# A change to a kernel

A Trainium2 kernel in Tile. Each change is traced through the code before it is run; then its result is given, and at the end why.

## The inputs

From the reference program:

~~~python
D_MODEL = 1024
BATCH = 1
SEQ = 512
DEPTH = 1
CTX_LEN = 256
GRID_W = 64
N_MIXERS = 3
LAYER_TYPES = tuple(i % N_MIXERS for i in range(DEPTH))
N_ATTN = LAYER_TYPES.count(0)
N_S5 = LAYER_TYPES.count(1)
N_HG = LAYER_TYPES.count(2)
DA_HEADS = 8
DA_HEAD_DIM = 64
DA_V_DIM = 2 * DA_HEAD_DIM
Q_BLOCK = 128
ROPE_THETA = 10000.0
S5_GROUP = 16
S5_GROUPS = D_MODEL // S5_GROUP
S5_STATE = 64
HG_HEADS = 8
HG_KEY = D_MODEL // HG_HEADS
HG_VAL = D_MODEL // HG_HEADS
HG_CHUNK = 32
PEER_HEADS = 8
PEER_NKEYS = 128
PEER_EXPERTS = PEER_NKEYS * PEER_NKEYS
PEER_QDIM = 256
PEER_TOPK = 16
PEER_BLOCK = 128
LN_EPS = 1e-5
RMS_EPS = 1e-6
DN_ALPHA = (2 * DEPTH) ** 0.25
DN_BETA = (8 * DEPTH) ** -0.25
kernel_name = "hybrid_diffattn_s5_hgrn2_peer_dit"
F32 = jnp.float32
~~~

The reference program's inputs, by name, type and shape:

~~~text
x: float32 [1, 512, 1024]
c: float32 [1, 1024]
ctx: float32 [1, 256, 1024]
c_ctx: float32 [1024]
ada_w: float32 [1, 1024, 6144]
ada_b: float32 [1, 6144]
ln_g: float32 [1, 2, 1024]
ln_b: float32 [1, 2, 1024]
da_w_in: float32 [1, 1024, 3072]
da_w_out: float32 [1, 1024, 1024]
da_lam_q: float32 [1, 2, 64]
da_lam_k: float32 [1, 2, 64]
da_subln: float32 [1, 128]
s5_lam_re: float32 [0, 2, 64, 64]
s5_lam_im: float32 [0, 2, 64, 64]
s5_log_dt: float32 [0, 2, 64]
s5_b_re: float32 [0, 2, 64, 64, 16]
s5_b_im: float32 [0, 2, 64, 64, 16]
s5_c_re: float32 [0, 2, 64, 16, 64]
s5_c_im: float32 [0, 2, 64, 16, 64]
s5_d: float32 [0, 1024]
s5_w_glu: float32 [0, 1024, 2048]
hg_w_in: float32 [0, 1024, 5120]
hg_w_out: float32 [0, 1024, 1024]
hg_norm: float32 [0, 1024]
hg_lb: float32 [1, 1024]
peer_wq: float32 [1, 1024, 2048]
peer_keys: float32 [1, 2, 128, 128]
peer_u: float32 [1, 16384, 1024]
peer_v: float32 [1, 16384, 1024]
~~~

## The kernel

This version passes the check below. Parts that the changes do not touch are left out, as marked.

~~~python
import math
from contextlib import ExitStack
import numpy as np
import concourse.bass as bass
import concourse.tile as tile
from concourse import mybir
F32 = mybir.dt.float32
FR = mybir.dt.float32r
BF = mybir.dt.bfloat16
HF = mybir.dt.float16
I32 = mybir.dt.int32
U32 = mybir.dt.uint32
AF = mybir.ActivationFunctionType
OP = mybir.AluOpType
AX = mybir.AxisListType
PSUM = bass.MemoryType.PSUM
D = 1024
T = 512
C = 256
S = T + C
KB = D // 128
H = 8
NT = T // 128
E = 16384
TK = 16
DT = 3
TD = DT * 128
SPILL = 48
WITH_CHOICE = {DT: (10, 0), 0: (11, 3), 1: (14, 3), 2: (9, 3)}
WITH_GATES = (2, 2)
HOLD = 3
CH = 16
OB = (2, 1, 2, 2)
GA = 1
GS = 2.0 ** 15
AHEAD = 6
TM = 5
# ... lines 38 to 44 stand in the diff
ADA_FROM = 0.55
ALPHA = 2.0 ** 0.25
LAM_INIT = 0.8 - 0.6 * math.exp(0.0)
def timed(units, start, length=1.0):
    total = max(sum(u[0] for u in units), 1e-9)
    out, done = [], 0.0
    for u in units:
        out.append((start + length * (done + 0.5 * u[0]) / total, u))
        done += u[0]
    return out
def interleave(*streams):
    at = [0] * len(streams)
    late = None
    while True:
        left = [i for i, s in enumerate(streams) if at[i] < len(s)]
        if not left:
            break
        i = min(left, key=lambda i: streams[i][at[i]][0])
        u = streams[i][at[i]][1]
        emit, after = u[1:3]
        if late and len(u) > 3:
            late()
            late = None
        if emit:
            emit()
        if late:
            late()
        late = after
        at[i] += 1
    if late:
        late()
class Pinned:
    def __init__(self, net, engine):
        self.net, self.engine = net, engine
    def __getattr__(self, name):
        def call(*args, **kwargs):
            ins = getattr(self.engine, name)(*args, **kwargs)
            self.net.pin(ins, ins)
            return ins
        return call
class Net:
    def __init__(self, tc, a, out, dump=None, stop=None):
        self.tc, self.nc, self.a, self.out = tc, tc.nc, a, out
        self.dump = dump or {}
        self.stop = stop
    def build(self):
        with ExitStack() as es:
            self.es = es
            tc = self.tc
            self.cp = es.enter_context(tc.tile_pool(name="cp", bufs=1))
            self.pinned = {}
            self.V = Pinned(self, self.nc.vector)
            self.A = Pinned(self, self.nc.scalar)
            self.T = Pinned(self, self.nc.tensor)
            self.P = Pinned(self, self.nc.gpsimd)
            self.consts()
            for phase in (self.attention, self.mix, self.peer):
                phase()
                if self.stop == phase.__name__ or self.stop == "route" and phase == self.peer:
                    break
            if self.stop == "attention":
                self.wh.release()
                self.wpool.release()
                self.onpool.release()
            if self.stop == "mix":
                self.u2p.release()
    def debug(self, name, ap):
        if name in self.dump:
            self.nc.sync.dma_start(self.dump[name], ap)
    def hi_lo(self, hi, lo, src, lo_engine=None, hi_engine=None):
        nc = self.nc
        (hi_engine or nc.scalar).activation(hi, src, AF.Copy)
        return (lo_engine or nc.vector).tensor_tensor(lo, src, hi.bitcast(F32), op=OP.subtract)
    def mm3(self, out, pairs, first=True, last=True):
        nc = self.nc
        n = len(pairs)
        for i, (lh, ll, rh, rl) in enumerate(pairs):
            ins = nc.tensor.matmul(out, lh, rh, start=first and i == 0, stop=False)
            begun = begun if i else ins
            nc.tensor.matmul(out, lh, rl, start=False, stop=False)
# ... lines 125 to 131 left out
    def consts(self):
# ... lines 133 to 143 left out
        self.modc = cp.tile([128, 32], F32, name="modc")
# ... lines 145 to 148 left out
    def attention(self):
        nc, a, tc = self.nc, self.a, self.tc
        self.dram = self.es.enter_context(tc.tile_pool(name="dram", bufs=1, space=bass.MemoryType.DRAM))
        op = self.onpool = tc.alloc_tile_pool(name="on", bufs=1, side="right")
# ... lines 153 to 165 left out
        def load(key):
            for k in range(len(RAW), min(key + 1, 24 + H)):
# ... lines 168 to 171 left out
        def split(key):
            for k in range(len(WU), min(key + 1, 24)):
# ... lines 174 to 178 left out
        self.pw = tc.alloc_tile_pool(name="pw", bufs=1, space=PSUM, reuse_waits="tile")
        qkv_bank = self.long_bank = lambda: self.pw.tile([128, 512], F32, name="qkv", bufs=3)
        FIRST = [(0, T, C), (0, 0, T), (1, 0, T)]
        with tc.tile_pool(name="st", bufs=1) as st, tc.tile_pool(name="stp", bufs=1, space=PSUM) as sp:
# ... lines 183 to 206 left out
            def weights(key):
                load(key)
                self.pin(self.loaded, self.loaded)
            def parted(key):
                hi = wp.tile([128, KB, 128], FR, name="whi", bufs=3)
                lo = wp.tile([128, KB, 128], FR, name="wlo", bufs=3)
                self.hi_lo(hi, lo, RAW[key], V, A)
                WU[key] = (hi, lo)
# ... lines 215 to 246 left out
            def sums(g, *which):
                for i in which:
                    key, lo, m = FIRST[i]
                    if g == 0:
                        BANKS[i] = qkv_bank()
                    hi_, lo_ = WU[key]
                    self.pin(*self.mm3(BANKS[i][:, :m], [(hi_[:, g], lo_[:, g], uh[:, g, lo:lo + m], ul[:, g, lo:lo + m])],
                                       first=g == 0, last=g == KB - 1))
            columns(0)
            tokens(0)
            weights(0)
            columns(1)
            tokens(1)
            weights(1)
            for g in range(2, 4):
                tokens(g)
                columns(g)
            for g in range(KB):
                split_columns(g, 0)
                if g > 0:
                    modulate(g - 1)
                if g > 1:
                    sums(g - 2, 0, 1)
                gains(g, 0)
                if g < 2:
                    keep(8)
                if g == 1:
                    parted(0)
                if g > 1:
                    sums(g - 2, 2)
                split_columns(g, 1)
                if g + 4 < KB:
                    tokens(g + 4)
                    columns(g + 4)
                gains(g, 1)
                if g < 2:
                    keep(16)
                if g > 0:
                    inputs(g - 1)
                if g == 1:
                    parted(1)
            weights(2)
            weights(3)
            SY.dma_start(cosT, a["cosT"])
            SY.dma_start(sinT, a["sinT"])
            modulate(KB - 1)
            sums(KB - 2, 0, 1, 2)
            inputs(KB - 1)
            parted(2)
            sums(KB - 1, 0, 1, 2)
            parted(3)
        ap = es.enter_context(tc.tile_pool(name="ap", bufs=1, reuse_waits="tile"))
        pq = es.enter_context(tc.tile_pool(name="pq", bufs=1, space=PSUM, reuse_waits="tile"))
        sbc = ap.tile([128, D], F32, name="sbc")
        nc.sync.dma_start(sbc, a["c_row"].to_broadcast([128, D]))
        lamt = ap.tile([128, 4, 64], F32, name="sq")
        nc.sync.dma_start(lamt, a["lam"].rearrange("(o a) d -> o a d", o=1).to_broadcast([128, 4, 64]))
        def weigh_second():
            nc.scalar.activation(sbc, sbc, AF.Silu)
            ls = ap.tile([128, 4], F32, name="ls")
            for c in range(2):
                nc.vector.scalar_tensor_tensor(lamt[:, c], lamt[:, c], 1.0, lamt[:, 2 + c], op0=OP.mult, op1=OP.mult,
                                               accum_out=ls[:, c:c + 1])
            nc.scalar.activation(ls[:, 2:4], ls[:, 0:2], AF.Exp)
            nc.vector.tensor_sub(ls[:, 0:1], ls[:, 3:4], ls[:, 2:3])
            nc.vector.tensor_scalar(self.nlam, ls[:, 0:1], -LAM_INIT, None, op0=OP.add)
        self.nlam = self.cp.tile([128, 1], F32, name="nlam")
        KS, QS, VT = {}, {}, {}
        def proj_units(R, name, key, lo, n, parts, pre, after):
            def part(i):
                def go():
                    if i == 0:
                        if pre:
                            pre()
                        split(key)
                        R[name] = qkv_bank()
                    if i == parts - 1:
                        load(key + 3)
                    hi_, lo_ = WU[key]
                    m = KB // parts
                    self.mm3(R[name][:, :n], [(hi_[:, kb], lo_[:, kb], uh[:, kb, lo:lo + n], ul[:, kb, lo:lo + n])
# ... lines 328 to 334 stand in the diff
            return [(cost, part(i), after if i == parts - 1 else None) for i in range(parts)]
        def rope(ps, kf):
            sw = ap.tile([128, T], F32, name="sw")
            for r in range(4):
                nc.scalar.activation(sw[32 * r:32 * r + 32], ps[32 * (r ^ 1):32 * (r ^ 1) + 32], AF.Copy)
            nc.vector.tensor_tensor(kf, ps, cosT, op=OP.mult)
            nc.vector.tensor_tensor(sw, sw, sinT, op=OP.mult)
            return sw
        def qkv_units(h):
# ... lines 344 to 351 stand in the diff
                R["sw"] = rope(R["k"], kf)
            def k_lat_post2():
                kh = R["kh"] = R.get("kh") or ap.tile([128, 2, S], FR, name="kh")
                kf = R["kf"]
                nc.vector.tensor_tensor(kf, kf, R["sw"], op=OP.add)
                self.hi_lo(kh[:, 0, :T], kh[:, 1, :T], kf)
            def k_ctx_part():
                kh = R["kh"] = R.get("kh") or ap.tile([128, 2, S], FR, name="kh")
                self.hi_lo(kh[:, 0, T:], kh[:, 1, T:], R["c"][:, :C])
            def k_ctx_post():
                k_ctx_part()
                k_send()
            def k_send():
                kh = R["kh"]
                for c in range(2):
                    ks = KS[h, c] = ap.tile([128, S], FR, name="ks", bufs=4)
                    for g in range(2):
                        nc.sync.dma_start(ks[64 * g:64 * g + 64].bitcast(F32), kh[64 * c:64 * c + 64, g].bitcast(F32))
            def q_post():
                qf = R["qf"] = ap.tile([128, T], F32, name="kf")
                R["sw"] = rope(R["q"], qf)
            def q_post2():
                qh = ap.tile([128, 2, S], FR, name="kh")
                qf = R["qf"]
                nc.vector.tensor_tensor(qf, qf, R["sw"], op=OP.add)
                nc.scalar.activation(qh[:, 0, :T], qf, AF.Copy, scale=0.125)
                nc.vector.scalar_tensor_tensor(qh[:, 1, :T], qf, 0.125, qh[:, 0, :T].bitcast(F32),
                                               op0=OP.mult, op1=OP.subtract)
                for c in range(2):
                    qs = QS[h, c] = ap.tile([128, 2, T], FR, name="qs", bufs=4)
                    for g in range(2):
                        self.stacked = nc.sync.dma_start(qs[64 * g:64 * g + 64].bitcast(F32),
                                                         qh[64 * c:64 * c + 64, :, :T].bitcast(F32))
            def v_tok(t):
                def go():
                    split(kv[1])
                    if t == 0:
                        for d in range(2):
                            VT[2 * p + d] = ap.tile([128, 2, 6, 128], FR, name="vt", bufs=3)
                    if t % 3 != 1:
                        R["v"] = qkv_bank().rearrange("p (a b) -> p a b", a=2)
                    ps = R["v", t] = R["v"]
                    if t == 5:
                        load(kv[1] + 3)
                    wv = lambda w, kb: w.rearrange("p a b -> p (a b)")[:, (kb % 4) * 256:(kb % 4 + 1) * 256]
                    ts = slice(t * 128, (t + 1) * 128)
                    self.mm3(ps[:, t % 3 % 2], [(uh[:, kb, ts], ul[:, kb, ts], wv(WU[kv[kb // 4]][0], kb), wv(WU[kv[kb // 4]][1], kb))
                                                for kb in range(KB)])
                    if t == 3:
                        split(kv[1] + 1)
                return go
            def v_post(t, n):
                def go():
                    ps = R["v", t]
                    for d in range(2):
                        vt = VT[2 * p + d]
                        self.hi_lo(vt[:, 0, t:t + n], vt[:, 1, t:t + n], ps[:, :n, d * 128:(d + 1) * 128])
                return go
            def vu(t):
                return [(2600, v_tok(t), None), (2600, v_tok(t + 1), v_post(t, 2)), (2600, v_tok(t + 2), v_post(t + 2, 1))]
            def with_post(units, i, post):
                cost, emit, after = units[i]
                units[i] = (cost, emit, lambda: (after and after(), post()))
                return units
            def k_units():
                return (proj_units(R, "k", kk, 0, T, 4, None, k_lat_post)
                        + with_post(proj_units(R, "c", kk, T, C, 2, None, k_ctx_post), 0, k_lat_post2))
            def q_units():
                return proj_units(R, "q", kq, 0, T, 4, None, q_post)
            if h == 0:
                R["c"], R["k"], R["q"] = [BANKS[i] for i in range(3)]
                V0 = with_post(vu(0), 0, q_post2)
                return ([(10, None, x) for x in (k_ctx_part, k_lat_post, k_lat_post2, k_send, q_post)]
# ... lines 425 to 433 stand in the diff
                def go():
                    ps = ST["s", t] = pq.tile([128, 2, S], F32, name="sc")
                    cut = ((0, 512, S), (0, 256, S))
                    for c in range(2):
                        for n0, n1 in zip(cut[c], cut[c][1:]):
                            for v in range(2):
                                nc.tensor.matmul(ps[:, c, n0:n1], QS[h, c][:, v, t * 128:(t + 1) * 128], KS[h, c][:, n0:n1],
                                                 start=v == 0, stop=v == 1)
                return go
            def score_post(t):
                def go():
                    m = ST["m", t] = ap.tile([128, 12], F32, name="m", bufs=4)
                    self.mark = nc.vector.tensor_reduce(m[:, 0:2], ST["s", t], axis=AX.X, op=OP.max, negate=True)
                    for c in range(2):
                        e = ST["e", t, c] = ap.tile([128, S], F32, name=f"e{c}", bufs=2 - c)
                        acc = self.s0[:, t, h:h + 1] if c == 0 else m[:, 3:4]
                        nc.scalar.activation(e, ST["s", t][:, c], AF.Exp, bias=m[:, c:c + 1], scale=1.0, accum_out=acc)
                return go
            def combine(t):
                def go():
                    m, e0, e1 = ST["m", t], ST["e", t, 0], ST["e", t, 1]
                    nc.vector.reciprocal(m[:, 5:6], m[:, 3:4])
                    nc.vector.scalar_tensor_tensor(m[:, 6:7], m[:, 5:6], self.nlam, self.s0[:, t, h:h + 1],
                                                   op0=OP.mult, op1=OP.mult)
                    nc.vector.scalar_tensor_tensor(e0, e1, m[:, 6:7], e0, op0=OP.mult, op1=OP.add)
                return go
            def trans(t, half):
                def go():
                    ps = ST["t", t, half] = pq.tile([128, 3, 128], F32, name="ta", bufs=2)
                    for j in range(3):
                        kb = 3 * half + j
                        nc.tensor.transpose(ps[:, j], ST["e", t, 0][:, kb * 128:(kb + 1) * 128], self.ident)
                return go
            def trans_post(t, half):
                def go():
                    if t % 2 == 0 and half == 0:
                        ST["a", t // 2] = ap.tile([128, 2, 6, 256], FR, name="at", bufs=2)
                    at = ST["a", t // 2]
                    s0 = (t % 2) * 128
                    self.hi_lo(at[:, 0, 3 * half:3 * half + 3, s0:s0 + 128], at[:, 1, 3 * half:3 * half + 3, s0:s0 + 128],
                               ST["t", t, half])
                return go
            def av(q, i):
                def go():
                    if i == 0:
                        ST["o", q] = pq.tile([128, 256], F32, name="ta", bufs=2)
                    at, vt = ST["a", q], VT[h]
                    self.mm3(ST["o", q],
                             [(vt[:, 0, k], vt[:, 1, k], at[:, 0, k], at[:, 1, k]) for k in range(3 * i, 3 * i + 3)],
                             first=i == 0, last=i == 1)
                return go
            def av_post(q):
                def go():
                    qs = slice(256 * q, 256 * q + 256)
                    nc.scalar.activation(self.osc[h][:, qs], ST["o", q], AF.Copy, scale=self.sub02)
                    if q == 0:
                        ST["sq"] = ap.tile([128, T], F32, name="sq")
                    nc.scalar.activation(ST["sq"][:, qs], ST["o", q], AF.Square)
                return go
            def rms():
                ST["ss"] = pq.tile([128, 512], F32, name="ta", bufs=2)
                for t in range(NT):
                    nc.tensor.matmul(ST["ss"][:, t:t + 1], ST["sq"][:, t * 128:(t + 1) * 128], self.ones, start=True, stop=True)
            def rms_post():
                v = ap.tile([128, 3, NT], F32, name="v", bufs=2)
                s0 = self.s0[:, :, h]
                nc.vector.scalar_tensor_tensor(v[:, 0], s0, 1e-6, s0, op0=OP.mult, op1=OP.mult)
                nc.vector.scalar_tensor_tensor(v[:, 0], ST["ss"][:, :NT], 1.0 / 128, v[:, 0], op0=OP.mult, op1=OP.add)
                vi = v.bitcast(I32)
                nc.vector.tensor_scalar(vi[:, 2], vi[:, 0], 1, None, op0=OP.logical_shift_right)
                nc.vector.tensor_scalar(vi[:, 1], vi[:, 2], -1.0, float(0x5f375a00), op0=OP.mult, op1=OP.add)
                for _ in range(3):
                    self.rsqrt_newton(v[:, 1], v[:, 0], v[:, 2])
                ST["r"] = v[:, 1]
            def scale():
                ST["b"] = pq.tile([128, 512], F32, name="ta", bufs=2)
                for t in range(NT):
                    nc.tensor.transpose(ST["b"][:, t * 128:(t + 1) * 128], ST["r"][:, t:t + 1].to_broadcast([128, 128]), self.ident)
            def scale_post():
                nc.vector.tensor_tensor(self.osc[h], self.osc[h], ST["b"], op=OP.mult)
                (waiting.append if self.wh is None else convert)(h)
            out = []
            for t in range(NT):
                out += [(t, score(t), score_post(t)), (t + 0.62, combine(t), None),
                        (t + 1.10, trans(t, 0), trans_post(t, 0)), (t + 1.30, trans(t, 1), trans_post(t, 1))]
            for q in range(2):
                out += [(2 * q + 2.6, av(q, 0), None), (2 * q + 2.7, av(q, 1), av_post(q))]
            out += [(5.2, rms, rms_post), (SCALE if h < H - 1 else 5.5, scale, scale_post)]
            return [(h + 1 + lag - (LAST if h == 7 else 0) + 0.25 * x, (0, e, p, 1)) for x, e, p in sorted(out, key=lambda u: u[0])]
        def ada_units(n0, n1):
            def one(n):
                def go():
                    for k in (n, n + 1):
                        if k < n1 and k not in AW:
                            AW[k] = ap.tile([128, D], F32, name="adw", bufs=2)
                            nc.scalar.dma_start(AW[k], a["ada_b2"][k])
                    ins = nc.vector.scalar_tensor_tensor(AW[n], AW[n], 1.0, sbc, op0=OP.mult, op1=OP.mult,
                                                         accum_out=self.modc[:, n:n + 1])
                    if self.mark:
                        self.behind(ins, self.mark)
                return (1000, None, go)
            return [one(n) for n in range(n0, n1)]
        AW, self.WH, Z = {}, {}, {}
        self.mark = None
        self.wh, waiting = None, []
        def convert(h):
            self.oh[h] = self.wh.tile([128, T], FR, name="oh", bufs=H)
            self.ol[h] = one(FR)
            self.hi_lo(self.oh[h], self.ol[h], self.osc[h])
        def gate():
            nc.vector.tensor_tensor(self.modc, self.modc, self.adab[:, 16:48], op=OP.add)
            self.row(sbc, self.modc, 0, qkv_bank)
            cols = self.cols
            nc.vector.tensor_scalar(cols[:, 2], self.modc[:, 16:24], 1.0, None, op0=OP.add)
            nc.vector.tensor_tensor(cols[:, 0], self.sml[:, 49:57], cols[:, 2], op=OP.mult)
            nc.vector.tensor_tensor(cols[:, 1], self.sml[:, 57:65], cols[:, 2], op=OP.mult)
            nc.vector.tensor_tensor(cols[:, 1], cols[:, 1], self.modc[:, 8:16], op=OP.add)
        def weigh(h):
            load(24 + h)
            w = RAW[24 + h].rearrange("p a b -> p (a b)")
            nc.vector.tensor_tensor(w, w, sbc, op=OP.mult)
        def split_out(h, pool):
            load(24 + h)
            names, bufs = (("whi", "wlo"), 3) if pool is wp else (("wh", "wl"), EARLY - 3)
            hi, lo = [pool.tile([128, KB, 128], FR, name=x, bufs=bufs) for x in names]
            self.hi_lo(hi, lo, RAW[24 + h])
            self.WH[h] = [x.rearrange("p a b -> p (a b)") for x in (hi, lo)]
            load(min(24 + h + 2, 22 + H))
        def end():
            up.release()
            self.wh = tc.alloc_tile_pool(name="wh", bufs=1, side="right", reuse_waits="tile")
            self.z = []
            for t in range(NT):
                self.z.append(self.wh.tile([128, D], F32, name="z", bufs=NT))
                nc.sync.dma_start(self.z[t], a["x"][t * 128:(t + 1) * 128])
        def early(b, h0, h1):
            def go():
                t, n = divmod(b, 2)
                if h0 == 0:
                    Z[b] = qkv_bank()
                self.project(Z[b], t, n, h0, h1, last=EARLY)
            def post():
                t, n = divmod(b, 2)
                z = self.z[t][:, 512 * n:512 * n + 512]
                o = ap.tile([128, 512], F32, name="kf")
                nc.vector.tensor_tensor(o, Z[b], sbc[:, 512 * n:512 * n + 512], op=OP.mult)
                nc.vector.scalar_tensor_tensor(z, z, ALPHA, o, op0=OP.mult, op1=OP.add)
            return (h1 - h0, go, post if h1 == EARLY else None)
        def late(b):
            def go():
                self.begin(*divmod(b, 2))
            return (H - 1 - EARLY, go, None)
        self.PO = {}
        lag = 0.12
        A, B, G = [], [], []
        for h in range(H):
            if h < 6:
                A += timed(qkv_units(h), h)
            B += attn_units(h)
        G += timed(ada_units(0, 32), ADA_FROM, GATES_AT - ADA_FROM)
        G.append((GATES_AT, (0, gate, None)))
        A += timed(qkv_units(6) + qkv_units(7), 6, 1.5)
        A.append((7.5, (0, None, end)))
        first = []
        for h in range(EARLY):
            first += [lambda h=h: split_out(h, wp if h < 3 else self.wh), lambda h=h: h in waiting and convert(h)]
        A += timed([(1, None, f) for f in first], 7.5, READY_FOR)
# ... lines 601 to 607 stand in the diff
            A.append((EARLY_AT + EARLY_FOR, (0, None, lambda h=h: split_out(h, wp))))
        A += [(LATE_AT, late(b)) for b in range(3)]
        B.sort(key=lambda u: u[0])
        interleave(A, B, G)
        es.close()
        self.debug("s0", self.s0)
        self.debug("modc", self.modc)
    def project(self, out, t, n, h0, h1, first=0, last=H):
        ts, ns = slice(t * 128, (t + 1) * 128), slice(n * 512, n * 512 + 512)
        self.mm3(out, [(self.oh[h][:, ts], self.ol[h][:, ts], self.WH[h][0][:, ns], self.WH[h][1][:, ns])
                       for h in range(h0, h1)], first=h0 == first, last=h1 == last)
    def begin(self, t, n):
        self.PO[t, n] = self.long_bank()
        self.project(self.PO[t, n], t, n, EARLY, H - 1, first=EARLY)
    def row(self, dst, cols, f0, bank, act=None, pe=None):
        act, pe = act or self.nc.scalar, pe or self.nc.tensor
        for f in range(KB):
            if f % 4 == 0:
                t = bank()
            pe.transpose(t[:, (f % 4) * 128:(f % 4 + 1) * 128], cols[:, f0 + f:f0 + f + 1].to_broadcast([128, 128]),
                                self.ident)
            if f % 4 == 3:
                act.activation(dst[:, (f - 3) * 128:(f + 1) * 128], t, AF.Copy)
    def norm_stats(self, pool, src, tag):
        nc = self.nc
        st = pool.tile([128, 2, 6], F32, name=tag + "st", bufs=2)
        for i in range(2):
            nc.vector.bn_stats(st[:, i], src[:, 512 * i:512 * i + 512])
        m = pool.tile([128, 8], F32, name=tag + "m", bufs=2)
        nc.vector.bn_aggr(m[:, 0:2], st.rearrange("p a b -> p (a b)"))
        nc.vector.tensor_scalar(m[:, 2:3], m[:, 1:2], 1e-5, None, op0=OP.add)
        nc.scalar.activation(m[:, 3:4], m[:, 2:3], AF.Sqrt)
        nc.vector.reciprocal(m[:, 4:5], m[:, 3:4])
        self.rsqrt_newton(m[:, 4:5], m[:, 2:3], m[:, 5:6])
        nc.vector.scalar_tensor_tensor(m[:, 6:7], m[:, 0:1], -1.0, m[:, 4:5], op0=OP.mult, op1=OP.mult)
        return m[:, 4:5], m[:, 6:7], m[:, 0:1], m[:, 4:5]
    def mix(self):
        nc, a, tc = self.nc, self.a, self.tc
        es = ExitStack()
        self.u2p = tc.alloc_tile_pool(name="u2p", bufs=1, reuse_waits="tile")
        self.u2h = self.u2p.tile([128, KB, T], FR, name="u2h")
        self.u2l = self.u2p.tile([128, KB, T], FR, name="u2l")
        mx = es.enter_context(tc.tile_pool(name="mx", bufs=1, reuse_waits="tile"))
        ps = es.enter_context(tc.tile_pool(name="mps", bufs=1, space=PSUM, reuse_waits="tile"))
        self.nd = self.dram.tile([NT, 128, D], F32, name="nd")
        self.hd = self.dram.tile([NT, 128, D], F32, name="hd")
        self.keys = self.u2p.tile([128, 2, 128], F32, name="keys")
        nc.sync.dma_start(self.keys, a["keysT"])
        self.Q, self.WQ, W, PQ = {}, {}, {}, {}
        for k in range(4):
            raw = self.WQ[k] = self.wh.tile([128, KB, 128], F32, name=("wh", "wl")[k // 2], bufs=2)
            nc.sync.dma_start(raw.rearrange("p a b -> p (a b)"), a["w_q"][k])
        def product(k, t0, t1):
            if t0 == 0:
                PQ[k] = ps.tile([128, 512], F32, name="b", bufs=2)
            (hi, lo), hs = W[k], slice(128 * t0, 128 * t1)
            self.pin(*self.mm3(PQ[k][:, hs], [(hi[:, kb], lo[:, kb], self.u2h[:, kb, hs], self.u2l[:, kb, hs]) for kb in range(KB)]))
        cols, V, A, PE = self.cols, self.V, self.A, self.T
        M, X, U = {}, {}, {}
        def total(t):
            z = self.z[t]
            for n in range(2):
                if (t, n) not in self.PO:
                    self.begin(t, n)
                self.project(self.PO[t, n], t, n, H - 1, H, first=EARLY)
            st = mx.tile([128, 2, 6], F32, name="st", bufs=4)
            m = M[t] = mx.tile([128, 8], F32, name="m", bufs=4)
            for n in range(2):
                ns = slice(512 * n, 512 * n + 512)
                V.tensor_tensor(z[:, ns], self.PO[t, n], z[:, ns], op=OP.add)
            for n in range(2):
                V.bn_stats(st[:, n], z[:, 512 * n:512 * n + 512])
            V.bn_aggr(m[:, 0:2], st.rearrange("p a b -> p (a b)"))
            V.tensor_scalar(m[:, 2:3], m[:, 1:2], 1e-5, None, op0=OP.add)
            A.activation(m[:, 3:4], m[:, 2:3], AF.Sqrt)
        def normed(t):
            m = M[t]
            V.reciprocal(m[:, 4:5], m[:, 3:4])
            self.rsqrt_newton(m[:, 4:5], m[:, 2:3], m[:, 5:6], V)
            V.scalar_tensor_tensor(m[:, 6:7], m[:, 0:1], -1.0, m[:, 4:5], op0=OP.mult, op1=OP.mult)
# ... lines 688 to 690 left out
        def turned(t):
            pool, name = (self.wpool, "wraw") if t == NT - 1 else (mx, "u")
            u = U[t] = pool.tile([128, KB, 128], F32, name=name, bufs=2)
# ... lines 694 to 704 left out
        def parts(t):
            ts = slice(t * 128, (t + 1) * 128)
            for ks in (slice(0, 4), slice(4, 8)):
                self.hi_lo(self.u2h[:, ks, ts], self.u2l[:, ks, ts], U[t][:, ks], V, A)
# ... lines 709 to 734 left out
        self.u3 = U[3]
# ... lines 736 to 743 left out
    def peer(self):
# ... lines 745 to 757 left out
        self.GR, self.held, self.prepared = {}, [], None
# ... lines 759 to 765 left out
        self.early = [j for j in range(128) if self.spilled(j)]
# ... lines 767 to 771 left out
        self.row(self.g2, self.modc, 24, self.bank, self.A, self.T)
        with tc.tile_pool(name="gt", bufs=1, reuse_waits="tile") as gt:
# ... lines 774 to 792 left out
        self.ahead(len(self.early) - self.done, 0, self.V)
# ... lines 794 to 810 left out
    def ahead(self, n, rows=0, lo_engine=None):
        for i in range(min(n, len(self.early) - self.done)):
            self.split_ahead(self.done + 3, lo_engine)
            self.up(self.early[self.done], self.ready[self.done], self.A)
# ... lines 815 to 818 left out
    def split_ahead(self, n, lo_engine=None):
        while len(self.ready) < min(n, len(self.early)):
            self.ready.append(self.split_up(self.early[len(self.ready)], self.A, lo_engine))
    def bank(self):
        return self.pv.tile([128, 512], F32, name="v", bufs=4)
    def scores(self):
# ... lines 825 to 827 left out
        with tc.tile_pool(name="qp", bufs=1, reuse_waits="tile") as qp:
# ... lines 829 to 842 left out
            def split(k):
                if k < 2 * H:
                    S[k] = [qp.tile([128, KB, 128], FR, name=x, bufs=2) for x in ("qhi", "qlo")]
                    self.A.activation(S[k][0], RAW[k], AF.Copy)
                    (nc.vector if k < 4 else self.P).tensor_tensor(S[k][1], RAW[k], S[k][0].bitcast(F32), op=OP.subtract)
                    load(k + 2 if k > 3 else 16)
            def product(k):
                hi, lo = S[k]
                pq = self.bank()
                self.pin(*self.mm3(pq, [(hi[:, kb], lo[:, kb], self.u2h[:, kb], self.u2l[:, kb]) for kb in range(KB)]))
                Q[k] = qp.tile([128, T], F32, name="q", bufs=2)
                self.A.activation(Q[k], pq, AF.Copy)
            split(2)
            split(3)
            for k in range(2 * H):
# ... lines 858 to 873 left out
                if k == 1:
# ... lines 875 to 881 left out
                    self.ag = self.pes.enter_context(tc.tile_pool(name="ag", bufs=1, side="right", reuse_waits="tile"))
                    self.ug = tc.alloc_tile_pool(name="ug", bufs=1, side="right", reuse_waits="tile")
                    row, skip = self.rows(0), []
                if 3 <= k < 13:
# ... lines 886 to 889 left out
                    if k > 4:
                        self.P.tensor_tensor(skip[t], skip[t], row[step], op=(OP.mult, OP.add)[step])
                        if step:
                            self.P.dma_start(self.hd[t], skip[t])
    def choose(self, t, then=None):
        tiles, rows = WITH_CHOICE[t]
# ... lines 896 to 985 left out
            self.AT[p] = (ug if self.spilled(j) else self.gp).tile([128, 2, TD], F32, name="at", bufs=2)
# ... lines 987 to 1063 left out
    def some(self, end, hold=0):
# ... lines 1065 to 1075 left out
    def down(self):
# ... lines 1077 to 1098 left out
            wh = pool.tile([128, TD], FR, name="wh", bufs=bufs)
            wl = pool.tile([128, TD], FR, name="wl", bufs=bufs)
# ... lines 1101 to 1111 left out
        at = lambda i: min(n0 + (256 - n0) * max(i, 0) // 116, 256)
        row, skip = [], {}
# ... lines 1114 to 1119 left out
        for j in range(128 - TM):
            if at(j - 1) == 256 and not row:
                row += self.rows(1)
                skip[DT] = self.residual(self.ag.tile([128, D], F32, name="gr", bufs=5), DT)
                self.finish(self.ag, row, skip, DT, [self.facc[:, :512], self.facc[:, 512:]])
# ... lines 1125 to 1136 left out
            prepare(j, fp if j > 130 - TM else None)
        for t in range(DT):
            skip[t] = self.residual(fp.tile([128, D], F32, name="h", bufs=3), t)
        for t in range(DT):
            for n in range(2):
                for j in range(128 - TM, 128):
                    accumulate(j, t, (n,))
            self.finish(fp, row, skip, t, acc[t])
        fp.release()
        vp.release()
        ap.release()
    def rows(self, i):
        row = []
        for n in (2 * i, 2 * i + 1):
            row.append(self.ag.tile([128, D], F32, name="gr", bufs=5))
            self.nc.sync.dma_start(row[-1], self.a["ln"][n:n + 1].to_broadcast([128, D]))
        return row
    def residual(self, h, t):
        self.nc.sync.dma_start(h, self.hd[t])
        return h
    def finish(self, fp, row, skip, t, f):
        nc = self.nc
        y = skip[t]
        for i in range(2):
            ns = slice(512 * i, 512 * i + 512)
            gf = fp.tile([128, 512], F32, name="gf", bufs=2)
            nc.vector.tensor_tensor(gf, f[i], self.g2[:, ns], op=OP.mult)
            nc.vector.scalar_tensor_tensor(y[:, ns], y[:, ns], ALPHA, gf, op0=OP.mult, op1=OP.add)
        scale, bias, mean, rstd = self.norm_stats(fp, y, "f")
        for i in range(2):
            ns = slice(512 * i, 512 * i + 512)
            if i == 1 and t != DT - 1:
                nc.scalar.activation(y[:, ns], y[:, ns], AF.Identity, bias=bias, scale=scale)
                nc.gpsimd.tensor_tensor(y[:, ns], y[:, ns], row[0][:, ns], op=OP.mult)
                nc.gpsimd.tensor_tensor(y[:, ns], y[:, ns], row[1][:, ns], op=OP.add)
            else:
                nc.vector.scalar_tensor_tensor(y[:, ns], y[:, ns], mean, row[0][:, ns], op0=OP.subtract, op1=OP.mult)
                nc.vector.scalar_tensor_tensor(y[:, ns], y[:, ns], rstd, row[1][:, ns], op0=OP.mult, op1=OP.add)
            nc.sync.dma_start(self.out[0, t * 128:(t + 1) * 128, ns], y[:, ns])
_OUT = ((1, 512, 1024), "float32")
def layout(x, c, ctx, c_ctx, ada_w, ada_b, ln_g, ln_b, da_w_in, da_w_out, da_lam_q, da_lam_k, da_subln,
           peer_wq, peer_keys, peer_u, peer_v, **unused):
    f = lambda v: np.ascontiguousarray(v)
    r = {}
    x, ctx = x[0], ctx[0]
    r["x"] = f(x)
    r["xT"] = f(x.T.reshape(KB, 128, T).transpose(1, 0, 2))
    r["cxT"] = f(ctx.T.reshape(KB, 128, C).transpose(1, 0, 2))
    r["cT"] = f(np.stack([c[0].reshape(KB, 128).T, c_ctx.reshape(KB, 128).T], axis=-1))
    r["c_row"] = f(c)
    r["ident"] = np.eye(128, dtype=np.float32)
    sml = np.zeros((128, 72), np.float32)
    sml[:, :48] = ada_b[0].reshape(48, 128).T
    sml[:, 48] = da_subln[0]
    sml[:, 49:57] = ln_g[0, 0].reshape(KB, 128).T
    sml[:, 57:65] = ln_b[0, 0].reshape(KB, 128).T
    r["sml"] = sml
    r["w_out"] = f(da_w_out[0])
    r["w_q"] = f(peer_wq[0].reshape(KB, 128, 16, 128).transpose(2, 1, 0, 3).reshape(16, 128, D))
    r["keysT"] = f(peer_keys[0].transpose(2, 0, 1))
    r["peer_u"], r["peer_v"] = f(peer_u[0]), f(peer_v[0])
    r["u_t"] = f(peer_u[0].reshape(128, 64, 2, KB, 128).transpose(1, 4, 2, 3, 0).reshape(64, 128, 2 * D))
    r["v_t"] = f(peer_v[0].reshape(128, 64, 2 * D).transpose(1, 0, 2))
    r["ln"] = f(np.stack([ln_g[0, 0], ln_b[0, 0], ln_g[0, 1], ln_b[0, 1]]))
    r["iota"] = np.tile(np.repeat(np.arange(128, dtype=np.float16), 2), (128, 1))
    k = np.arange(TK)
    r["kst"] = np.tile(np.stack([np.where(k < 4, 16 * k, 48 + 4 * k), k]).astype(np.float32), (128, 1, 1))
    r["lam"] = f(np.concatenate([da_lam_q[0], da_lam_k[0]], axis=0))
    r["ada_a"] = f(ada_w[0][:, :2048].reshape(KB, 128, 2, KB, 128).transpose(3, 1, 0, 2, 4).reshape(KB, 128, 2048))
    r["ada_b2"] = f(ada_w[0][:, 2048:].T.reshape(32, 128, D))
    inv = (np.float32(10000.0) ** (-np.arange(16, dtype=np.float32) / np.float32(16))).astype(np.float32)
    row = np.repeat(np.arange(T // 64, dtype=np.float32), 64)
    col = np.tile(np.arange(64, dtype=np.float32), T // 64)
    ang = np.concatenate([row[:, None] * inv, col[:, None] * inv], axis=-1)
    cos, sin = np.cos(ang).T, np.sin(ang).T
    r["cosT"] = f(np.tile(cos, (4, 1)).astype(np.float32))
    r["sinT"] = f(np.concatenate([-sin, sin, -sin, sin], axis=0).astype(np.float32))
    w = da_w_in[0].reshape(KB, 128, 3, H, 128)
    wqk = w[:, :, :2].reshape(KB, 128, 2, H, 2, 32, 2).transpose(2, 3, 1, 0, 4, 6, 5).reshape(2, H, 128, D)
    wv = w[:, :, 2].reshape(2, 4, 128, 4, 256).transpose(3, 0, 2, 1, 4).reshape(4, 2, 128, D)
# ... lines 1217 to 1223 stand in the diff
    a = {n: nc.dram_tensor(f"in_{n}_dram", v.shape, mybir.dt.from_np(v.dtype), kind="ExternalInput").ap()
         for n, v in arrays.items()}
    out = nc.dram_tensor("out_0_dram", _OUT[0], F32, kind="ExternalOutput").ap()
    with tile.TileContext(nc) as tc:
        Net(tc, a, out, dump, stop).build()
def kernel(**inputs):
    import concourse.bacc as bacc
    from concourse.bass_utils import run_bass_kernel_spmd
    nc = bacc.Bacc("TRN2", target_bir_lowering=False, num_devices=1)
    arrays = layout(**{n: np.asarray(v) for n, v in inputs.items()})
    program(nc, arrays)
    r = run_bass_kernel_spmd(nc, [{f"in_{n}_dram": v for n, v in arrays.items()}], core_ids=[0])
    return r.results[0]["out_0_dram"]
~~~

## The check

Each version is built for the chip and then run in the instruction-level simulator with its race detector on. The run must end, and the outputs must be finite and agree with the reference within bounds. A version can fail by a data race, a semaphore race, a deadlock, NaN or inf, wrong values, a read of memory that it has not written, or a refusal by the build. The simulator fills memory that was never written with NaN and refuses most reads of bytes that still belong to an earlier tile. Tile gives a tile its slot at its first write; tiles of one tag take their slots in the order in which the code first writes them, while other ready work may be reordered; a deadlock over slots is found when the kernel is built.

## Change 1, to the kernel above

~~~diff
--- before.py
+++ after.py
@@ -38,7 +38,7 @@
 QT = 1
 LAST = 0.2
 EARLY = 5
-EARLY_AT, EARLY_FOR, READY_FOR, LATE_AT = 7.8, 1.4, 0.4, 9.25
+EARLY_AT, EARLY_FOR, READY_FOR, LATE_AT = 7.62, 1.58, 0.4, 9.25
 GATES_AT = 7.9
 SCALE = 8.0
 WARM = 28
@@ -328,7 +328,7 @@
                                               for kb in range(i * m, (i + 1) * m)], first=i == 0, last=i == parts - 1)
                     if i == 0:
                         split(key + 1)
-                    if i == 2 and key in (1, 7, 13, 21):
+                    if i == 2 and key in (1, 7, 13, 19):
                         split(key + 2)
                 return go
             cost = 3 * KB * 0.42 * n / parts
@@ -344,8 +344,6 @@
             p, odd = divmod(h, 2)
             kk, kq = (6 * p + 5, 6 * p + 4) if odd else (6 * p, 6 * p + 1)
             kv = (6 * p + 2, 6 * p + 3)
-            if p == 3:
-                (kk, kq), kv = ((21, 20) if odd else (18, 19)), (22, 23)
             R = {}
             def k_lat_post():
                 kf = R["kf"] = ap.tile([128, T], F32, name="kf")
@@ -425,9 +423,9 @@
                         + with_post(V0, 1, weigh_second))
             if odd:
                 U = q_units() + with_post(k_units(), 0, q_post2)
-                return U + vu(0) + vu(3) if p == 3 else vu(3) + U
+                return vu(3) + U
             U = k_units() + q_units()
-            return U + [(10, None, q_post2)] if p == 3 else U + with_post(vu(0), 0, q_post2)
+            return U + with_post(vu(0), 0, q_post2)
         def attn_units(h):
             ST = {}
             def score(t):
@@ -601,7 +599,7 @@
         P = []
         for b in range(0, 2 * NT, 3):
             g = range(b, min(b + 3, 2 * NT))
-            P += [early(i, 0, 3) for i in g] + [early(i, 3, EARLY) for i in g]
+            P += [early(i, h, h + 1) for h in range(EARLY) for i in g]
         A += timed(P, EARLY_AT, EARLY_FOR)
         for h in range(EARLY, H):
             G.append((8.2 + 0.2 * (h - EARLY), (0, None, lambda h=h: weigh(h))))
@@ -1217,7 +1215,7 @@
     units = []
     for p in range(4):
         even, odd, v = [wqk[1, 2 * p], wqk[0, 2 * p]], [wqk[0, 2 * p + 1], wqk[1, 2 * p + 1]], [wv[p, 0], wv[p, 1]]
-        units += even + v + odd if p < 3 else even + odd + v
+        units += even + v + odd
     r["w_qkv"] = f(np.stack(units))
     return r
 def program(nc, arrays, dump=None, stop=None):
~~~

### Trace

1. The diff, hunk by hunk.
   - Constants: `EARLY_AT` 7.8 to 7.62 and `EARLY_FOR` 1.4 to 1.58. These set the stream keys of the `early` units, which use PSUM tag `qkv` (bufs=3).
   - `proj_units`: the extra `split(key + 2)` moves from key 21 to key 19 (tags `whi`, `wlo`, bufs=3).
   - `qkv_units` head: the special key numbers for p == 3 go.
   - `qkv_units` return: heads 6 and 7 take the unit order of other pairs (tag `vt`, `qkv` banks).
   - `P`: `early(i, h, h + 1)` for each h replaces the blocks 0..3 and 3..5.
   - Layout: `w_qkv` for p == 3 becomes even + v + odd.

2. Weight numbering at p = 3. The host list now gives `even` at 18, 19, `v` at 20, 21 and `odd` at 22, 23. The kernel has `kk, kq = (6 * p + 5, 6 * p + 4) if odd else (6 * p, 6 * p + 1)`, so head 6 reads k from 18 and q from 19. Head 7 reads q from 22 and k from 23, and `kv` is (20, 21). `even` is `[wqk[1], wqk[0]]`, k then q; `odd` is `[wqk[0], wqk[1]]`, q then k. Every index names the right matrix.

3. Do the splits arrive before their reads? Key 18 at i == 0 splits 19. Key 19 at i == 0 splits 20 and at i == 2 splits 21, so `v_tok(0)`, which reads both 20 and 21, finds them. With 19, 20 and 21 live, the three `whi` slots hold them once 18 has been consumed by the k and c units, which precede q. `v_tok(3)` ends with `split(kv[1] + 1)` = `split(22)`. Key 22 at i == 0 splits 23, and `split(24)` is bounded by 24. The bodies of `load` and `split` are left out, but their printed bounds cover these keys. No unwritten weight read results.

4. Do the `vt` tiles cycle wrongly? `VT[6]` and `VT[7]` are named at `v_tok(0)` of head 6. Costs: k 5160, c about 2580, q 5160, three v units 7800, so 20700 per head and 41400 over 1.5. The first v unit is centred at 6 + 1.5 * 14200 / 41400 = 6.51. With three slots, `VT[7]` takes the slot of `VT[4]`, last read by `av(1, 1)` of head 4 at 4 + 1.12 + 0.25 * 4.7 = 6.295, emitted earlier. `av` of head 6 starts at 7.12 + 0.65 = 7.77, long after head 7's `vu(3)`. Closed by those keys.

5. Accumulation flags of the new early units. `self.project(Z[b], t, n, h0, h1, last=EARLY)` uses `first=h0 == first` and `last=h1 == last`. For h = 0 start is set, for h = 1..3 neither, for h = 4 stop. `Z[b] = qkv_bank()` runs only at h0 == 0 and the post is returned only at h1 == 5. Three open groups sit in three separate [128, 512] F32 tiles of 2 KiB, one bank each. The Trainium skill's PSUM page says that a start clears bits in its own bank only, so interleaving b = 0, 1, 2 loses no sums.

6. Are `WH[h]` and `oh[h]` present for the earlier start? `interleave` takes each stream in list order: `u = streams[i][at[i]][1]`. In stream A the ten `first` units come before P whatever their keys. `scale(4)` is emitted at 4 + 3.12 = 7.12, before 7.5, so `convert` for each of heads 0..4 is emitted before the early units that read that head. This closes.

7. What else uses the `qkv` tag near this time? The gate: `G.append((GATES_AT, (0, gate, None)))` with `GATES_AT = 7.9`. It calls `self.row(sbc, self.modc, 0, qkv_bank)`; in `row`, `if f % 4 == 0: t = bank()` takes a bank at f = 0 and f = 4. So two further tiles of the three-slot tag are used, each written by PE transposes and read by `act.activation(dst[...], t, AF.Copy)` into `sbc`.

8. Order before the change. P costs sum to 8 * 5 = 40, each cost unit 1.4 / 40 = 0.035. `early(0, 0, 3)` is keyed 7.8 + 1.5 * 0.035 = 7.8525 and `early(1, 0, 3)` 7.9575. The last `first` unit is at 7.5 + 0.4 * 9.5 / 10 = 7.88. So Z[0] came, then the gate at 7.9 with two banks, then Z[1] and Z[2]. One slot held Z[0], the other two served the gate and were freed by its copies. That order closes.

9. Order after the change. 40 units of cost 1 span 1.58, so the step is 0.0395. The keys are 7.63975 (Z[0]), 7.67925 (Z[1]), 7.71875 (Z[2]), 7.758, 7.797, 7.837, 7.876, then 7.916. After the `first` unit at 7.88, stream A's next seven heads are all below 7.9. Stream G's gate therefore is emitted only after Z[0], Z[1] and Z[2] have each had their h = 0 product, with heads 1 complete and one unit of head 2. B units may fall between, but the keys fix A against G.

10. Can any of the three banks be freed before the gate needs one? The last reader of Z[0] is its `post`, returned from `early(0, 4, 5)`, the 13th unit, keyed 7.62 + 12.5 * 0.0395 = 8.114. It does `nc.vector.tensor_tensor(o, Z[b], sbc[:, ...], op=OP.mult)`. Z[1] and Z[2] are read by the same form later still. All three reads come after the gate in code order, so each must see the gate's write of `sbc`.

11. The dependency is followed round. The gate's first transpose writes the fourth live tile of tag `qkv`, so it needs a slot of Z[0..2]. A slot is released after all accessors of its tile, including the post. The post needs `sbc` as written by the gate's activation; that activation reads the gate's transpose. Transpose waits for Z[0], Z[0] waits for post, post waits for activation, activation waits for transpose. Reordering of ready work cannot help: tiles of one tag are first written in code order, and none of these four becomes ready. `pw` gives this tag `bufs=3`, with no fourth slot.

12. Remaining places. `late(b)` at 9.25 takes `qkv` banks after all early posts in stream A's list, as before. The sum 7.62 + 1.58 leaves the later `split_out` at 9.2. SBUF tags keep their sizes. Nothing there is met sooner.

13. Weighing: the weight renumbering and the partial sums hold. The earlier early phase puts three accumulators on all three `qkv` banks ahead of the gate whose result their evacuation needs. That cycle is present on every schedule and should be found over slots when the kernel is built, before any value is computed. The forecast is a deadlock.

Verdict before the run: it deadlocks (chance of passing: 3 in 100).

### Result

The version deadlocked.

~~~text
DeadlockException: Deadlock detected!
Tile wh_4181 (needed by I-4182, InstDMACopy from kernel.py::657) is waiting for a slot of tag 'wh' (without tag= or offset=, a tile's tag is its name) of pool 'wh' (bufs=2); all of that tag's slots are held by wh_3614, wh_3650.
Tile wl_4185 (needed by I-4186, InstDMACopy from kernel.py::657) is waiting for a slot of tag 'wl' (without tag= or offset=, a tile's tag is its name) of pool 'wh' (bufs=2); all of that tag's slots are held by wl_3615, wl_3651.
Tile qkv_3704 (needed by I-3705, InstMatmult from kernel.py::625) is waiting for a slot of tag 'qkv' (without tag= or offset=, a tile's tag is its name) of pool 'pw' (bufs=3); all of that tag's slots are held by qkv_3671, qkv_3679, qkv_3683.
If the tiles on a line above must be live at the same time, raise bufs= for their tag or give some of them another tag.
  line 1232, in kernel: program(nc, arrays)
  line 1225, in program: with tile.TileContext(nc) as tc:
~~~

## Trying a fix

Step 11 found this cycle: qkv_3704 is the gate's bank, taken in `row`, and qkv_3671, qkv_3679 and qkv_3683 are Z[0..2], filling bufs=3. The wh and wl lines follow from it. The gate must precede Z[0]; moving `GATES_AT` keeps the earlier phase.

~~~diff
--- before.py
+++ after.py
@@ -40,5 +40,5 @@
 EARLY = 5
 EARLY_AT, EARLY_FOR, READY_FOR, LATE_AT = 7.62, 1.58, 0.4, 9.25
-GATES_AT = 7.9
+GATES_AT = 7.85
 SCALE = 8.0
 WARM = 28
~~~

P follows the ten `first` units, the last two keyed 7.84 and 7.88, so a gate at 7.85 takes both banks before Z[0]. The last ada unit moves to about 7.736; its deferred body is flushed by the next unit, at 7.76 at the latest, before the gate reads `modc`. The new unit order of heads 6 and 7 repeats earlier pairs. A slot fault in left-out weight loading remains the small risk. Chance of passing: 88 in 100.

The patched version passed the check.

The run confirms that with the gate at 7.85 no slot cycle remains and the check's values hold, though not on a chip. The patch cures the fault and gives up Z[0]'s place ahead of the gate; by the keys, putting `EARLY_AT` back to 7.8 would not serve, since with the single-head units and `EARLY_FOR` at 1.58 Z[2] would be keyed 7.89875, still ahead of a gate at 7.9. "The gate must precede Z[0]" is too strong: before the change Z[0] came first, and one free slot is enough. No hunk was tested alone.

## Why change 1 failed

The deciding rule comes from the check's text and the message: a tile waits until its tag has a free slot, and tiles of one tag are first written in code order. Before the change only Z[0] came ahead of the gate. Z[1] was keyed 7.9575, after the gate at 7.9, so the gate could take slots whose release needed nothing that the gate had yet to write.

On a chip. The build stops while the instructions are being ordered, so no program exists and nothing reaches a chip.

The trace in hindsight. Steps 9 to 11 decided it, and the message confirms them.

Step 9 holds in its details too. `gate` stands in the emit place of `(0, gate, None)`, so `interleave` runs it at its own key, 7.9, before the eighth early unit at 7.916, and one unit of head 2 precedes it. No unit of another stream falls between the seven early units after the `first` unit at 7.88. That unit also holds them back in the patched version, where a gate at 7.85 is emitted before all of them although Z[0] is keyed 7.63975.

Step 13 is wrong to lay the three open accumulators on the earlier phase alone. With the new constants but the old blocks of three heads, Z[2] would be keyed 7.62 + 7.5 * 0.0395 = 7.916, after the gate, and one slot would be left. With the old constants and the single-head units, Z[2] would be keyed 7.8 + 2.5 * 0.035 = 7.8875, ahead of the gate. By the keys it is the finer split in `P` that fills all three banks; neither combination was run.

Step 3 leans on the left-out bodies of `load` and `split`. The patched version's pass shows the renumbering, the `vt` cycle and the split accumulation, taken together, within the check's bounds.

To carry over. When accumulators are opened earlier or more finely interleaved, count the slots of their tag at every other user emitted before their evacuation. Then check whether that evacuation reads something the other user has yet to write.
